# Final normalisation stage: base-row copies and the last two output tiles shared among the Activation, GpSimd and Vector engines

A Trainium2 kernel in raw Bass, reviewed for correctness before it was run.

## The reference

~~~python
import math
import jax
import jax.numpy as jnp
from jax import lax
import numpy as np
D_MODEL = 1024
BATCH = 1
SEQ = 1024
DEPTH = 1
DEC_BATCH = 1
DEC_SEQ = 32
PAST_LEN = 2048
CHUNK = 64
D_MIX = D_MODEL
D_MLSTM = D_MIX // 2
N_MLSTM_HEADS = 4
DH = D_MLSTM // N_MLSTM_HEADS
D_POOL = D_MIX - D_MLSTM
POOL_WINDOWS = (2, 4, 8, 16)
N_POOL_GROUPS = len(POOL_WINDOWS)
D_POOL_GROUP = D_POOL // N_POOL_GROUPS
POOL_STATE = max(POOL_WINDOWS) - 1
D_IN = 4 * D_MLSTM + 2 * N_MLSTM_HEADS + D_POOL
N_EXPERT_GROUPS = 4
EXPERTS_PER_GROUP = 4
N_EXPERTS = N_EXPERT_GROUPS * EXPERTS_PER_GROUP
TOP_K_INNER = 2
D_EXPERT = 512
EPS = 1e-6
M_INIT = -1e30
kernel_name = "hymba_mlstm_multipool_hiermoe_stream_step"
def rmsnorm(x, g):
    xf = x.astype(jnp.float32)
    r = lax.rsqrt(jnp.mean(xf * xf, axis=-1, keepdims=True) + EPS)
    return (xf * r).astype(x.dtype) * g
def mlstm_chunk_step(carry, inp):
    C, n, m = carry
    q, k, v, gi, lf = inp
    L = q.shape[2]
    b = jnp.cumsum(lf, axis=-1)
    causal = jnp.tril(jnp.ones((L, L), dtype=bool))
    log_d = jnp.where(causal, b[..., :, None] - b[..., None, :] + gi[..., None, :], -jnp.inf)
    log_inter = b + m[..., None]
    m_t = jnp.maximum(log_inter, jnp.max(log_d, axis=-1))
    d = jnp.exp(log_d - m_t[..., None])
    inter = jnp.exp(log_inter - m_t)
    s = jnp.einsum('bhtd,bhsd->bhts', q, k) * d
    num = inter[..., None] * jnp.einsum('bhtd,bhdv->bhtv', q, C) + jnp.einsum('bhts,bhsv->bhtv', s, v)
    den = inter * jnp.einsum('bhtd,bhd->bht', q, n) + jnp.sum(s, axis=-1)
    h = num / jnp.maximum(jnp.abs(den), jnp.exp(-m_t))[..., None]
    m_new = m_t[..., -1]
    w_s = jnp.exp(b[..., -1:] - b + gi - m_new[..., None])
    decay = jnp.exp(b[..., -1] + m - m_new)
    C_new = decay[..., None, None] * C + jnp.einsum('bhs,bhsd,bhsv->bhdv', w_s, k, v)
    n_new = decay[..., None] * n + jnp.einsum('bhs,bhsd->bhd', w_s, k)
    return (C_new, n_new, m_new), h
def mlstm_run(q, k, v, gi, lf, C, n, m):
    L = q.shape[2]
    if L <= CHUNK:
        (C, n, m), h = mlstm_chunk_step((C, n, m), (q, k, v, gi, lf))
        return h, C, n, m
    def to_chunks(a):
        a = a.reshape(a.shape[0], a.shape[1], L // CHUNK, CHUNK, *a.shape[3:])
        return jnp.moveaxis(a, 2, 0)
    (C, n, m), hs = lax.scan(mlstm_chunk_step, (C, n, m),
                             (to_chunks(q), to_chunks(k), to_chunks(v), to_chunks(gi), to_chunks(lf)))
    h = jnp.moveaxis(hs, 0, 2).reshape(q.shape)
    return h, C, n, m
def pool_mix(u, buf, pos0, pool_w, pool_scale):
    B, L, _ = u.shape
    full = jnp.concatenate([buf.astype(u.dtype), u], axis=1)
    uf = full.astype(jnp.float32)
    cs = jnp.concatenate([jnp.zeros((B, 1, D_POOL), jnp.float32), jnp.cumsum(uf, axis=1)], axis=1)
    pos = pos0 + jnp.arange(L)
    outs = []
    for g, w in enumerate(POOL_WINDOWS):
        sl = slice(g * D_POOL_GROUP, (g + 1) * D_POOL_GROUP)
        s = cs[:, POOL_STATE + 1:POOL_STATE + 1 + L, sl] - cs[:, POOL_STATE + 1 - w:POOL_STATE + 1 - w + L, sl]
        cnt = jnp.minimum(pos + 1, w).astype(jnp.float32)
        dlt = s / cnt[None, :, None] - uf[:, POOL_STATE:, sl]
        outs.append(jnp.einsum('bld,de->ble', dlt, pool_w[g].astype(jnp.float32)))
    out = jnp.concatenate(outs, axis=-1) * pool_scale.astype(jnp.float32)
    return out.astype(u.dtype), full[:, -POOL_STATE:, :]
def hier_moe(x, w_rg, b_rg, w_re, b_re, w_gate, w_up, w_down):
    B, L, _ = x.shape
    pg = jax.nn.softmax(jnp.einsum('bld,dg->blg', x, w_rg).astype(jnp.float32) + b_rg, axis=-1)
    pg_top, g_idx = lax.top_k(pg, 1)
    le = (jnp.einsum('bld,de->ble', x, w_re).astype(jnp.float32) + b_re).reshape(B, L, N_EXPERT_GROUPS, EXPERTS_PER_GROUP)
    le = jnp.take_along_axis(le, g_idx[..., None], axis=-2)[..., 0, :]
    pe = jax.nn.softmax(le, axis=-1)
    pv, pi = lax.top_k(pe, TOP_K_INNER)
    pv = pv / jnp.sum(pv, axis=-1, keepdims=True)
    inner = jnp.einsum('blk,blke->ble', pv, jax.nn.one_hot(pi, EXPERTS_PER_GROUP, dtype=jnp.float32))
    gates = (pg_top[..., None] * jax.nn.one_hot(g_idx[..., 0], N_EXPERT_GROUPS, dtype=jnp.float32)[..., None]
             * inner[..., None, :]).reshape(B, L, N_EXPERTS).astype(x.dtype)
    y = jnp.zeros_like(x)
    for e in range(N_EXPERTS):
        hid = jax.nn.silu(x @ w_gate[e]) * (x @ w_up[e])
        y = y + gates[..., e:e + 1] * (hid @ w_down[e])
    return y
def trunk_layer(x, C, n, m, buf, pos0, norm1_g, w_in, b_gates, mh_norm_g, pool_w, pool_scale, w_out,
                norm2_g, w_rg, b_rg, w_re, b_re, w_gate, w_up, w_down):
    B, L, _ = x.shape
    H = N_MLSTM_HEADS
    h = rmsnorm(x, norm1_g)
    p = h @ w_in
    def heads(a):
        return a.reshape(B, L, H, DH).transpose(0, 2, 1, 3).astype(jnp.float32)
    q = heads(p[..., 0:D_MLSTM])
    k = heads(p[..., D_MLSTM:2 * D_MLSTM]) * (DH ** -0.5)
    v = heads(p[..., 2 * D_MLSTM:3 * D_MLSTM])
    o = p[..., 3 * D_MLSTM:4 * D_MLSTM].astype(jnp.float32)
    bg = b_gates.astype(jnp.float32)
    gi = (p[..., 4 * D_MLSTM:4 * D_MLSTM + H].astype(jnp.float32) + bg[:H]).transpose(0, 2, 1)
    lf = jax.nn.log_sigmoid(p[..., 4 * D_MLSTM + H:4 * D_MLSTM + 2 * H].astype(jnp.float32) + bg[H:]).transpose(0, 2, 1)
    u = p[..., 4 * D_MLSTM + 2 * H:]
    hm, C, n, m = mlstm_run(q, k, v, gi, lf, C, n, m)
    hm = hm * lax.rsqrt(jnp.mean(hm * hm, axis=-1, keepdims=True) + EPS)
    hm = hm.transpose(0, 2, 1, 3).reshape(B, L, D_MLSTM) * mh_norm_g.astype(jnp.float32) * jax.nn.sigmoid(o)
    hp, buf = pool_mix(u, buf, pos0, pool_w, pool_scale)
    mix = jnp.concatenate([hm.astype(x.dtype), hp], axis=-1)
    x = x + mix @ w_out
    x = x + hier_moe(rmsnorm(x, norm2_g), w_rg, b_rg, w_re, b_re, w_gate, w_up, w_down)
    return x, C, n, m, buf
def setup_inputs(seed: int = 0) -> dict:
    key = jax.random.key(seed)
    ks = jax.random.split(key, 24)
    f32 = jnp.float32
    H = N_MLSTM_HEADS
    def nrm(k, shape, scale):
        return jax.random.normal(k, shape, f32) * scale
    b_gates = jnp.concatenate([nrm(ks[8], (DEPTH, H), 0.1),
                               jnp.linspace(3.0, 6.0, H, dtype=f32)[None, :] + nrm(ks[9], (DEPTH, H), 0.1)], axis=-1)
    return {
        'x_prompt': nrm(ks[0], (BATCH, SEQ, D_MODEL), 1.0),
        'x_sample': nrm(ks[1], (DEC_BATCH, DEC_SEQ, D_MODEL), 1.0),
        'state_mlstm_C': nrm(ks[2], (DEPTH, DEC_BATCH, H, DH, DH), 0.05),
        'state_mlstm_n': nrm(ks[3], (DEPTH, DEC_BATCH, H, DH), 0.05),
        'state_mlstm_m': nrm(ks[4], (DEPTH, DEC_BATCH, H), 1.0),
        'cache_pool': nrm(ks[5], (DEPTH, DEC_BATCH, POOL_STATE, D_POOL), 1.0),
        'norm1_g': 1.0 + nrm(ks[6], (DEPTH, D_MODEL), 0.02),
        'w_in': nrm(ks[7], (DEPTH, D_MODEL, D_IN), D_MODEL ** -0.5),
        'b_gates': b_gates,
        'mh_norm_g': 1.0 + nrm(ks[10], (DEPTH, D_MLSTM), 0.02),
        'pool_w': nrm(ks[11], (DEPTH, N_POOL_GROUPS, D_POOL_GROUP, D_POOL_GROUP), D_POOL_GROUP ** -0.5),
        'pool_scale': 1.0 + nrm(ks[12], (DEPTH, D_POOL), 0.1),
        'w_out': nrm(ks[13], (DEPTH, D_MIX, D_MODEL), D_MIX ** -0.5),
        'norm2_g': 1.0 + nrm(ks[14], (DEPTH, D_MODEL), 0.02),
        'w_router_group': nrm(ks[15], (DEPTH, D_MODEL, N_EXPERT_GROUPS), D_MODEL ** -0.5),
        'b_router_group': nrm(ks[16], (DEPTH, N_EXPERT_GROUPS), 0.01),
        'w_router_expert': nrm(ks[17], (DEPTH, D_MODEL, N_EXPERTS), D_MODEL ** -0.5),
        'b_router_expert': nrm(ks[18], (DEPTH, N_EXPERTS), 0.01),
        'w_gate': nrm(ks[19], (DEPTH, N_EXPERTS, D_MODEL, D_EXPERT), D_MODEL ** -0.5),
        'w_up': nrm(ks[20], (DEPTH, N_EXPERTS, D_MODEL, D_EXPERT), D_MODEL ** -0.5),
        'w_down': nrm(ks[21], (DEPTH, N_EXPERTS, D_EXPERT, D_MODEL), D_EXPERT ** -0.5),
        'norm_f_g': 1.0 + nrm(ks[22], (D_MODEL,), 0.02),
    }
def reference(x_prompt, x_sample, state_mlstm_C, state_mlstm_n, state_mlstm_m, cache_pool,
              norm1_g, w_in, b_gates, mh_norm_g, pool_w, pool_scale, w_out, norm2_g,
              w_router_group, b_router_group, w_router_expert, b_router_expert,
              w_gate, w_up, w_down, norm_f_g):
    B = x_prompt.shape[0]
    H = N_MLSTM_HEADS
    xp, xs = x_prompt, x_sample
    Cp_l, np_l, mp_l, bp_l = [], [], [], []
    Cs_l, ns_l, ms_l, bs_l = [], [], [], []
    for l in range(DEPTH):
        lw = (norm1_g[l], w_in[l], b_gates[l], mh_norm_g[l], pool_w[l], pool_scale[l], w_out[l], norm2_g[l],
              w_router_group[l], b_router_group[l], w_router_expert[l], b_router_expert[l],
              w_gate[l], w_up[l], w_down[l])
        C0 = jnp.zeros((B, H, DH, DH), jnp.float32)
        n0 = jnp.zeros((B, H, DH), jnp.float32)
        m0 = jnp.full((B, H), M_INIT, jnp.float32)
        buf0 = jnp.zeros((B, POOL_STATE, D_POOL), xp.dtype)
        xp, Cp, np_, mp, bp = trunk_layer(xp, C0, n0, m0, buf0, 0, *lw)
        xs, Cs, ns, ms, bs = trunk_layer(xs, state_mlstm_C[l].astype(jnp.float32), state_mlstm_n[l].astype(jnp.float32),
                                         state_mlstm_m[l].astype(jnp.float32), cache_pool[l], PAST_LEN, *lw)
        Cp_l.append(Cp); np_l.append(np_); mp_l.append(mp); bp_l.append(bp)
        Cs_l.append(Cs); ns_l.append(ns); ms_l.append(ms); bs_l.append(bs)
    y_prompt = rmsnorm(xp, norm_f_g)
    y_sample = rmsnorm(xs, norm_f_g)
    return (y_prompt, y_sample,
            jnp.stack(Cp_l), jnp.stack(np_l), jnp.stack(mp_l), jnp.stack(bp_l),
            jnp.stack(Cs_l), jnp.stack(ns_l), jnp.stack(ms_l), jnp.stack(bs_l))
_drawn_inputs = setup_inputs
def setup_inputs(seed=0):
    import zlib
    import numpy as np
    out = dict(_drawn_inputs(seed))
    spreads = {}
    factors = {'mh_norm_g': 3.517,
     'b_router_group': 5.02,
     'b_router_expert': 25.015,
     'norm_f_g': 8.017,
     'norm2_g': 3.296}
    for name, (base, spread) in spreads.items():
        noise = np.random.default_rng([zlib.crc32(name.encode()), seed]).standard_normal(out[name].shape)
        drawn = base * np.exp(spread * noise) if base else spread * noise
        out[name] = jnp.asarray(drawn.astype(out[name].dtype))
    for name, factor in factors.items():
        out[name] = (out[name] * factor).astype(out[name].dtype)
    return out
~~~

## The kernel before

This version passed the check below.

Parts that the change does not touch are left out, as marked.

~~~python
import concourse.bass as bass
from concourse import mybir
from contextlib import ExitStack
def hymba_step(nc, x_prompt, x_sample, state_C, state_n, state_m, cache_pool, norm1_g, w_in, b_gates,
               mh_norm_g, pool_w, pool_scale, w_out, norm2_g, w_rg, b_rg, w_re, b_re,
               w_gate, w_up, w_down, norm_f_g,
               y_prompt, y_sample, C_prompt, n_prompt, m_prompt, pool_prompt,
               C_sample, n_sample, m_sample, pool_sample):
    F32, I32, U32 = mybir.dt.float32, mybir.dt.int32, mybir.dt.uint32
    ALU, ACT, AX = mybir.AluOpType, mybir.ActivationFunctionType, mybir.AxisListType
    P = 128
    D = x_prompt.shape[2]
    SEQ, DEC = x_prompt.shape[1], x_sample.shape[1]
    H, DH = state_C.shape[2], state_C.shape[3]
    DM = H * DH
    NG, GW = pool_w.shape[1], pool_w.shape[2]
    HIST = cache_pool.shape[2]
    DIN = w_in.shape[2]
    NE, FE = w_gate.shape[1], w_gate.shape[3]
    EG = w_rg.shape[2]
    EPG = NE // EG
    EPS = 1e-6
    M_INIT = -1e30
    KD = D // P
    KF = FE // P
    NT = SEQ // P + 1
    LAST = NT - 1
    DECP = 1
    TILE = [0, NT - 1] + list(range(1, NT - 1))
    ROWS = [DEC if t == DECP else P for t in range(NT)]
    START = [TILE[t] * P for t in range(NT)]
    PAIR = P + DEC
    TOK = SEQ + DEC
    V1 = DH + 1
    Q0, K0, V0, O0, G0, U0 = 0, DM, 2 * DM, 3 * DM, 4 * DM, 4 * DM + 2 * H
    NP, RP, NQ = 5, 30, 4
    BLOCK = NP * RP
    PIECE = D // NQ
    MAXB = -(-TOK // BLOCK)
    CAP = MAXB * BLOCK
    SLOTS = ((30, 1), (30, 1), (26, 6), (27, 2), (28, 2), (30, 2))
    NS = sum(n for _, n in SLOTS)
    SIZES = [NP * r for r, n in SLOTS for _ in range(n)] + [BLOCK] * (NE - NS)
    NB = 2 * NE + 1
    assert NB >= NE + max((2 * TOK - m * min(SIZES)) // BLOCK + m for m in range(NE + 1))
    assert CAP >= min(SIZES) + -(-(TOK - min(SIZES)) // BLOCK) * BLOCK
    TABLE = -(-(NE * CAP + 32 * NP) // P) * P
    NR = EG + NE
    YB = ((5, 0, 3), (6, 3, 6), (7, 6, 8))
    GB = (2, 3, 4, 0)
    KH, FH = KD // 2, KF // 2
    ids_d = nc.dram_tensor("ids_d", [TABLE, 2], F32).ap()
    h2_d = nc.dram_tensor("h2_d", [TOK + 1, D], F32).ap()
    ab_d = nc.dram_tensor("ab_d", [2, H, P], F32).ap()
    z_d = nc.dram_tensor("z_d", [TOK + 1, D], F32).ap()
    z_q = z_d.rearrange("t (q d) -> (t q) d", q=NQ)
    ctx = ExitStack()
    with ctx:
        def sb(name, shape, dt=F32):
            return ctx.enter_context(nc.sbuf_tensor(name, shape, dt))
        def sem(name):
            return ctx.enter_context(nc.semaphore(name))
# ... lines 63 to 126 left out
        HM = sb("HM", [P, P])
# ... lines 128 to 132 left out
        slotf = sb("slotf", [P, 2, NT])
        fs = sb("fs", [P, 5, NT + 2])
        idraw = sb("idraw", [P, NP, 2])[:, :, :]
        idt = sb("idt", [P, NP], I32)[:, :]
        slots = sb("slots", [P, 2, NT], I32)
        RS = sorted(set(r for r, _ in SLOTS))
# ... lines 139 to 141 left out
        NEAR = 4096.0
# ... lines 143 to 151 left out
        off = 2 * KD * FE + KF * D
        xg = wout[:, 0:2, :].rearrange("p a b -> p (a b)")[:, 0:NP * PIECE].rearrange("p (a d) -> p a d", a=NP)
        xgT = wout[:, 2:4, :].rearrange("p a b -> p (a b)")[:, 0:KD * NP * 32].rearrange(
            "p (k a i) -> p k a i", k=KD, a=NP)
        yrow = wout[:, 4:6, :].rearrange("p a b -> p (a b)")[:, 0:NP * PIECE].rearrange("p (a d) -> p a d", a=NP)
        hid = win[:, off:off + KF * BLOCK].rearrange("p (k n) -> p k n", k=KF)
        off += KF * BLOCK
# ... lines 159 to 168 left out
        frow = win[:, off:off + 4].bitcast(I32).rearrange("p (a n) -> p a n", n=2)
        off += 4
        xgS = win[:, off:off + KD * NP * 32].rearrange("p (k a i) -> p k a i", k=KD, a=NP)
        assert off + KD * NP * 32 <= 15 * D
        PICKED = (LAST - 1, LAST)
        xp = [win[:, (15 + i) * D:(16 + i) * D].rearrange("p (k f) -> p k f", k=KD) for i in range(2)]
        xg1 = win[:, 17 * D:17 * D + NP * PIECE].rearrange("p (a d) -> p a d", a=NP)
        pick = [win[:, 19 * D + i * BLOCK:19 * D + (i + 1) * BLOCK].rearrange("p (a i) -> p a i", a=NP) for i in range(2)]
        PICKB = ((2, 0, 3), (3, 3, 6), (0, 6, 8))
        yb = [win[:, t * D:(t + 1) * D] for t in range(NT)]
        fb = [win[:, (15 + i) * D:(16 + i) * D] for i in range(2)]
        fy = [win[:, (17 + i) * D:(18 + i) * D] for i in range(2)]
        scrap = win[:, 19 * D:20 * D]
        FROWS = ((NP - 1) * RP, RP)
        FBANK = ((5, 6), (7, 1))
        nfg = wout[:, 6, :]
        GROUPS = (range(0, 2), range(2, 5), range(5, NT))
        xa = [xn[:, :], xn2[:, :]] + [m[:, :, :].rearrange("p k t -> p (k t)")[:, 0:D] for m in (hT, h2T, mixT)]
        xa += [xbuf[:, t % 4, :] for t in range(NT - 4, NT)]
        B = [ctx.enter_context(nc.psum_tensor(f"bank{i}", [P, 512], F32)) for i in range(8)]
        def bank(i, rows, a, b):
            return B[i][0:rows, 0:a * b].rearrange("p (a b) -> p a b", a=a)
        x_in = [sem(f"x_in{i}") for i in range(4)]
        names = ["win_v", "win_o", "win_q", "win_k", "win_gu", "wout_in", "g1_in", "ident_ready", "small_in", "late_in", "ids_zeroed", "h2_filled",
                 "consts", "pool_step", "act_step", "dve_step",
                 "rs0", "xn_ready", "xT_done", "hT_ready", "v_done", "v_ready", "o_done", "eo_ready",
                 "sig_ready", "q_done", "q_ready", "k_done", "k_ready", "g_read", "gz_ready",
                 "gexp", "gu1", "gln", "gl_ready", "gT_done", "gT_read", "scan_ready", "hexp",
                 "hmT_done", "hmt_ready", "dec4_ready", "dec_done", "dcy_ready", "ab_out", "ab_in", "d_ready", "st_done",
                 "p_ready", "pt_ready", "kt_done", "kw_ready", "num_done", "upd_done", "nsb_ready",
                 "state_ready", "hv_ready", "hs0", "hm_ready", "hmt2_done", "mixa_ready", "u_done",
                 "u_ready", "dlt_ready", "pm_done", "mixb_ready", "out0_done", "out_done", "x1_ready", "rs20",
                 "xn2_ready", "x1_stored", "h2_stored", "h2T_done", "h2T_ready", "lo_done", "lgT_ready", "lg_done",
                 "lo_read", "rexp_in", "rexp", "route_ready", "rank_done", "rank_read", "slot_ready",
                 "scat0", "scat1", "hist_done", "hist_ready", "ul_ready", "ulT_done", "ul_out", "nT_done", "nT_out",
                 "stores", "table_ready"]
        S = {n: sem(n) for n in names}
        gathered = sem("gathered")
        first = [sem(f"first{c}") for c in range(NP)]
        z_rows = [sem(f"z_rows{t}") for t in range(NT)]
        y_out, y_last = sem("y_out"), sem("y_last")
        last_done, base_in = sem("last_done"), sem("base_in")
        mixed, fs1, fo_ready = sem("mixed"), sem("fs1"), sem("fo_ready")
        rolled, y_gated, added = sem("rolled"), sem("y_gated"), sem("added")
        fid_in, f_step = sem("fid_in"), sem("f_step")
        xp_ready, pick_ready, picked = sem("xp_ready"), sem("pick_ready"), sem("picked")
        turned, base_scaled = sem("turned"), sem("base_scaled")
        w_loaded = [sem(f"w_loaded{c}") for c in range(6)]
        ids_in, carried = sem("ids_in"), sem("carried")
        xt_raw, gx_ready = sem("xt_raw"), sem("gx_ready")
        gu_half, gu_done = sem("gu_half"), sem("gu_done")
        silu_ready, hid_ready, d0_used = sem("silu_ready"), sem("hid_ready"), sem("d0_used")
        dn_done, y_ready = sem("dn_done"), sem("y_ready")
        fs0, yo_ready, nf_in = sem("fs0"), sem("yo_ready"), sem("nf_in")
        def hT_of(t, k):
            return hT[:, k, P:PAIR] if t == DECP else hT[:, k, 0:P]
        def m_before(t):
            return m0p[:, :] if t == 0 else m0s[:, :] if t == DECP else mfin[:, (TILE[t] - 1) % 2:(TILE[t] - 1) % 2 + 1]
# ... lines 227 to 229 left out
        PAIRED = ((4, 0), (6, 1), (2, 5))
# ... lines 231 to 243 left out
        OG = (DM + 2 * H) // 2
# ... lines 245 to 249 left out
        SMALL, LATE = 6, 8
        @block.sync
        def _(sp):
# ... lines 253 to 283 left out
            sp.dma_start(ids_d.rearrange("(p n) a -> p n a", p=P), empty[:, :, :]).then_inc(S["ids_zeroed"], 16)
            for rows in (h2_d, z_d):
                sp.dma_start(rows[TOK, :].rearrange("(p n) -> p n", p=P), wr[:, 0, NR:NR + D // P]).then_inc(S["ids_zeroed"], 16)
            load_x(3)
            def load_gate_up(e, half):
                for n, (dst, src) in enumerate(((wg, w_gate), (wu, w_up))):
                    sp.dma_start(dst[:, half * KH:(half + 1) * KH, :],
                                 src[0, bass.ds(e, 1), :, :].rearrange(
# ... lines 292 to 298 left out
            def spread_a(t):
                R = ROWS[t]
# ... lines 301 to 307 left out
            for t in range(NT):
                R = ROWS[t]
# ... lines 310 to 317 left out
                after(sp, "x1_ready", 2 * (t + 1))
                for q in range(NQ):
                    sp.dma_start(z_d[START[t]:START[t] + R, q * PIECE:(q + 1) * PIECE].rearrange("p (m i) -> p m i", m=KD),
                                 xbuf[0:R, t % 4, :].rearrange("p (m q i) -> p m q i", m=KD, q=NQ)[:, :, q, :]
                                 ).then_inc(S["x1_stored"], 16)
                after(sp, "xn2_ready", t + 1)
# ... lines 324 to 326 left out
                if t + 4 < NT:
                    after(sp, "x1_stored", 16 * NQ * (t + 1))
                    after(sp, "h2T_done", t + 1)
                    load_x(t + 4)
# ... lines 331 to 350 left out
            after(sp, "stores", 16 * 8)
            sp.dma_start(nfg, norm_f_g.rearrange("(a d) -> a d", a=1).broadcast_to([P, D])).then_inc(nf_in, 16)
            sp.wait_ge(added, 16 * NP * (sooner + 2))
            for t in range(NT):
                sp.dma_start(xa[t][0:ROWS[t], :], z_d[START[t]:START[t] + ROWS[t], :]).then_inc(z_rows[t], 16)
            after(sp, "stores", 16 * 8)
        @block.gpsimd
        def _(pool):
# ... lines 359 to 367 left out
            pool.wait_ge(S["ident_ready"], 1)
            link(g.memset(empty[:, :, 0], float(NQ * TOK)))
            link(g.memset(empty[:, :, 1], 0.0))
            link(g.memset(ones[:, :], 1.0))
# ... lines 372 to 382 left out
            link(g.memset(ulast[:, 0], 0.0))
            for q in range(NQ):
                link(g.memset(qf[32 * q:32 * q + 32, :], float(q)))
            link(g.iota(ioi[:, :], pattern=[[1, 64]], base=0, channel_multiplier=0))
# ... lines 387 to 394 left out
            for c, r in enumerate(RS):
                link(g.tensor_scalar(past[:, c, 0:1], fs[:, 3, 0:1], float(r), float(NQ * TOK), ALU.is_ge, ALU.mult))
                link(g.tensor_tensor(past[:, c, 0:1], past[:, c, 0:1], qf[:, :], ALU.add))
            g.memset(pad[:, :], 0.0).then_inc(S["consts"], 1)
            def carry_wait():
                g.tensor_tensor(pad[:, 1:2], pad[:, 0:1], pad[:, 0:1], ALU.mult).then_inc(carried, 1)
            def pool_mean(t):
                R = ROWS[t]
# ... lines 403 to 416 left out
                if t > 0:
                    after(pool, "pm_done", t)
                for n, (s, o) in enumerate(((sA, 14), (sB, 12), (sA, 8), (sB, 0))):
                    link(g.tensor_scalar(dlt[:, n, 0:R], s[:, n, o:o + R], 1.0 / (2 << n), None, ALU.mult))
                if t == 0:
                    for n, (s, o) in enumerate(((sA, 14), (sB, 12), (sA, 8), (sB, 0))):
                        link(g.tensor_tensor(dlt[:, n, 0:16], s[:, n, o:o + 16], inv0[:, n, :], ALU.mult))
                g.tensor_tensor(dlt[:, :, 0:R], dlt[:, :, 0:R], cur[:, :, HIST:HIST + R],
                                ALU.subtract).then_inc(S["dlt_ready"], 1)
                pool.wait_ge(S["dlt_ready"], t + 1)
            def causal(t):
                R = ROWS[t]
# ... lines 429 to 431 left out
            def scatter(t):
                R = ROWS[t]
                after(pool, "slot_ready", t + 1)
                for n, name in enumerate(("scat0", "scat1")):
                    g.indirect_dma_start(out=ids_d, out_offset=bass.IndirectOffsetOnAxis(
                        ap=slots[0:R, n, t:t + 1].bitcast(U32), axis=0),
                        in_=ent[0:R, n, t, :], in_offset=None).then_inc(S[name], 16)
                for name in ("scat0", "scat1"):
                    after(pool, name, 16 * (t + 1))
            h2_q = h2_d.rearrange("t (q d) -> (t q) d", q=NQ)
            def gather_tokens(to, dst=xg):
                for c in range(NP):
# ... lines 444 to 446 left out
            def load_ids(row):
                src = ids_d[bass.ds(row, 32 * NP), :].rearrange("(i a) n -> i (a n)", a=NP)
                pool.dma_start(idraw.rearrange("p a n -> p (a n)"), src.unsqueeze(0).broadcast_to([NQ, 32, 2 * NP])
                               ).then_inc(ids_in, 16)
            def add_quarter(keep=True):
# ... lines 452 to 480 left out
            def scatter_rows():
                for c in range(NP):
                    g.indirect_dma_start(out=z_q, out_offset=bass.IndirectOffsetOnAxis(ap=idp[:, c:c + 1].bitcast(U32), axis=0),
                                         in_=yrow[:, c, :], in_offset=None, compute_op=ALU.add,
                                         bounds_check=NQ * TOK - 1, oob_is_err=False).then_inc(added, 16)
            def add_block(k, r, n, first=False):
                if not first:
# ... lines 488 to 530 left out
            fetch_block(3, 6)
            after(pool, "x1_stored", 16 * NQ * NT)
            def turn(k, r, first=False):
                load_ids(row_of(k + 3))
# ... lines 535 to 537 left out
            k0 = 2
            for c, (r, count) in enumerate(SLOTS[1:]):
                end = sooner + 1 if c == len(SLOTS) - 2 else k0 + count
                with pool.Fori(k0, end) as k:
# ... lines 542 to 546 left out
            for a in range(NP):
                i, at = (0, a * RP) if a < NP - 1 else (1, 0)
                pool.dma_start(fid[at:at + RP, i, :], pieces[a]).then_inc(fid_in, 16)
            pool.wait_ge(carried, 7 * sooner + 13)
            add_block(sooner + 2, RP, 7 * sooner + 13)
            pool.wait_ge(fid_in, 16 * NP)
            f = [0]
            def flink(ins):
                f[0] += 1
                ins.then_inc(f_step, 1)
                pool.wait_ge(f_step, f[0])
            flink(g.tensor_scalar(fcol[:, :, 0], fid[:, :, 0], 1.0 / NQ, None, ALU.mult))
            flink(g.tensor_scalar(fcol[:, :, 1], fcol[:, :, 0], float(SEQ), float(4 * SEQ), ALU.is_lt, ALU.mult))
            flink(g.tensor_tensor(fcol[:, :, 1], fcol[:, :, 1], fcol[:, :, 0], ALU.add))
            flink(g.tensor_scalar(fcol[:, :, 1], fcol[:, :, 1], -float(SEQ), None, ALU.add))
            flink(g.tensor_copy(frow, fcol))
            pool.wait_ge(added, 16 * NP * (sooner + 2))
            carry_wait()
            for i, n in enumerate(FROWS):
                g.indirect_dma_start(out=fb[i][0:n, :], out_offset=None, in_=z_d, in_offset=bass.IndirectOffsetOnAxis(
                    ap=frow[0:n, i, 0:1].bitcast(U32), axis=0)).then_inc(base_in, 16)
            for t in range(NT):
                R = ROWS[t]
                pool.wait_ge(yo_ready, t + 1)
                dst = y_prompt[0, START[t]:START[t] + R, :] if t != DECP else y_sample[0, :, :]
                pool.dma_start(dst, yb[t][0:R, :]).then_inc(y_out, 16)
            pool.wait_ge(y_out, 16 * NT)
            for at, i in enumerate((1, 0)):
                n = FROWS[i]
                pool.wait_ge(fo_ready, at + 1)
                stand(2 + i)
                for c, (dst, rows) in enumerate(((y_prompt[0], SEQ), (y_sample[0], DEC))):
                    g.indirect_dma_start(out=dst, out_offset=bass.IndirectOffsetOnAxis(
                        ap=frow[0:n, i, c:c + 1].bitcast(U32), axis=0), in_=fy[i][0:n, :], in_offset=None,
                        bounds_check=rows - 1, oob_is_err=False).then_inc(y_last, 16)
            pool.wait_ge(y_last, 16 * 4)
        @block.scalar
        def _(act):
            step = [0]
# ... lines 586 to 589 left out
            a = nc.scalar
            def rsqrt_start(src, rows, c, n, scale, done):
                link(a.activation(sm[0:rows, c:c + n], src, ACT.Ln, bias=epst[0:rows, :], scale=scale))
                a.activation(sm[0:rows, c + n:c + 2 * n], sm[0:rows, c:c + n], ACT.Exp, scale=-0.5).then_inc(S[done], 1)
            def norm_in(t):
                R = ROWS[t]
# ... lines 596 to 600 left out
            def v_out(t):
                R, b = ROWS[t], t % 2
                after(act, "v_done", t + 1)
                if t == DECP:
                    for h in range(H):
                        last = a.activation(vaug[0:R, b, h, 0:DH], B[turn_a(t)][R * h:R * h + R, 0:DH], ACT.Copy)
                    last.then_inc(S["v_ready"], 1)
                    return
                a.activation(vaug[0:R, b, :, 0:DH], bank(turn_a(t), R, H, DH), ACT.Copy).then_inc(S["v_ready"], 1)
            def o_out(t):
                R, b = ROWS[t], t % 2
                after(act, "o_done", t + 1)
                if t == DECP:
                    w = (DM + 2 * H) // H
                    a.activation(sig[:, b, 0:w], B[turn_b(t)][:, 0:w], ACT.Exp, scale=-1.0).then_inc(S["eo_ready"], 1)
                    return
                if t >= 2:
                    after(act, "hm_ready", t - 1)
                a.activation(sig[0:R, b, 0:OG], B[turn_b(t)][0:R, 0:OG], ACT.Exp, scale=-1.0)
                a.activation(sig[0:R, b, OG:DM], B[turn_g(t)][0:R, 0:DM - OG], ACT.Exp, scale=-1.0
                             ).then_inc(S["eo_ready"], 1)
            def decay_matrix(t):
                R = ROWS[t]
# ... lines 624 to 628 left out
            def route_exps(t):
                R = ROWS[t]
# ... lines 631 to 633 left out
            def q_k_pair():
                for which, (dst, name, scale) in enumerate(((qT, "q", 1.0), (kT, "k", DH ** -0.5))):
                    after(act, name + "_done", 2)
                    for t in (0, DECP):
                        R, b = ROWS[t], t % 2
                        a.activation(dst[:, b, 0:3, 0:R], pair_of(which, t, 0), ACT.Copy, scale=scale)
                        a.activation(dst[:, b, 3:4, 0:R], pair_of(which, t, 1), ACT.Copy, scale=scale
                                     ).then_inc(S[name + "_ready"], 1)
            def u_pair():
                after(act, "u_done", 2)
                for t in (0, DECP):
                    R, b = ROWS[t], t % 2
                    a.activation(ubuf[:, b, 0:3, HIST:HIST + R], pair_of(2, t, 0), ACT.Copy)
                    a.activation(ubuf[:, b, 3:4, HIST:HIST + R], pair_of(2, t, 1), ACT.Copy).then_inc(S["u_ready"], 1)
            def q_k(t):
                R, b = ROWS[t], t % 2
                after(act, "q_done", t + 1)
                a.activation(qT[:, b, :, 0:R], bank(turn_a(t), P, H, R), ACT.Copy).then_inc(S["q_ready"], 1)
                after(act, "k_done", t + 1)
                a.activation(kT[:, b, :, 0:R], bank(turn_b(t), P, H, R), ACT.Copy, scale=DH ** -0.5).then_inc(S["k_ready"], 1)
            def gates_u(t):
                R, b = ROWS[t], t % 2
                after(act, "gz_ready", t + 1)
                a.activation(sm[0:R, 60:64], sm[0:R, 56:60], ACT.Exp, scale=-1.0).then_inc(S["gexp"], 1)
                after(act, "gu1", t + 1)
                a.activation(sm[0:R, 68:72], sm[0:R, 64:68], ACT.Ln).then_inc(S["gln"], 1)
# ... lines 660 to 665 left out
                after(act, "dlt_ready", t)
                a.activation(ubuf[:, b, :, HIST:HIST + R], bank(turn_a(t), P, NG, R), ACT.Copy).then_inc(S["u_ready"], 1)
            def head_norm(t):
                R = ROWS[t]
# ... lines 670 to 673 left out
            def head_exps(t):
                R = ROWS[t]
                mprev = m_before(t)
                after(act, "scan_ready", t + 1)
                a.activation(HM[32:32 + H, 0:R], A4[:, 0:R], ACT.Exp, bias=mprev)
                a.activation(HM[64:64 + H, 0:R], mrun[:, t % 2, 0:R], ACT.Exp, scale=-1.0)
                a.activation(HM[96:96 + H, 0:R], HM[0:H, 0:R], ACT.Exp, bias=A4[:, R - 1:R])
                a.activation(dec1[:, :], A4[:, R - 1:R], ACT.Exp, bias=mprev).then_inc(S["hexp"], 1)
            def mix_a(t):
                R = ROWS[t]
                after(act, "hmt2_done", t + 1)
                a.activation(mixT[:, 0:H, 0:R], bank(4, P, H, R), ACT.Copy).then_inc(S["mixa_ready"], 1)
            def norm_2(t):
                R = ROWS[t]
# ... lines 688 to 692 left out
                if t in PICKED:
                    a.activation(xp[t - PICKED[0]], xbuf[:, t % 4, :].rearrange("p (f k) -> p k f", k=KD), ACT.Copy
                                 ).then_inc(xp_ready, 1)
            act.dma_start(g1[:, :], norm1_g[0, :].rearrange("(k p) -> p k", p=P), allow_slow_non_contiguous=True).then_inc(S["g1_in"], 16)
# ... lines 697 to 700 left out
            for i in range(NT + 2):
                if i == NT:
# ... lines 703 to 706 left out
                    norm_2(LAST)
                    continue
                if i + 1 < NT and i != 1:
                    norm_in(i + 1)
# ... lines 711 to 735 left out
            for n in range(2):
                last = a.activation(uout[:, n, :], B[4 + n][0:HIST, :], ACT.Copy)
            last.then_inc(S["ul_out"], 1)
            after(act, "nT_done", 1)
            a.activation(gt[:, :, :], B[6][0:H, 0:2 * P].rearrange("p (a b) -> p a b", a=2), ACT.Copy
                         ).then_inc(S["nT_out"], 1)
            after(act, "state_ready", NT)
# ... lines 743 to 746 left out
            after(act, "nT_out", 1)
            for n, no in enumerate((n_prompt, n_sample)):
                act.dma_start(no[0, 0], gt[:, n, :]).then_inc(S["stores"], 16)
            after(act, "ul_out", 1)
# ... lines 751 to 754 left out
                n = NP * r
                for f in range(KF):
                    act.wait_ge(gu_done, 4 * j + (f + 1))
                    act.wait_ge(hid_ready, 4 * j + max(f - 1, 0))
                    a.activation(sgl[:, f % 2, 0:n], B[GB[f]][:, 0:n], ACT.Silu).then_inc(silu_ready, 1)
            j0 = 1
            for r, count in SLOTS:
                with act.Fori(j0, j0 + count) as j:
                    expert(j, r)
                j0 += count
            after(act, "table_ready", 1)
            nblocks = act.value_load(tabi[0:1, 2 * (NB + 1):2 * (NB + 1) + 1], min_val=NE, max_val=NB)
            with act.Fori(NS + 1, nblocks + 1) as j:
                expert(j, RP)
            act.preload_act_table_set("natural_log_exp_and_others")
            for group in GROUPS:
                c0, c1 = group[0], group[-1] + 1
                for t in group:
                    R = ROWS[t]
                    act.wait_ge(z_rows[t], 16)
                    link(a.activation(scrap[0:R, :], xa[t][0:R, :], ACT.Square, accum_out=fs[0:R, 0, t:t + 1]))
                link(a.activation(fs[:, 1, c0:c1], fs[:, 0, c0:c1], ACT.Ln, bias=epst[:, :], scale=1.0 / D))
                a.activation(fs[:, 2, c0:c1], fs[:, 1, c0:c1], ACT.Exp, scale=-0.5).then_inc(fs0, 1)
            for at, i in enumerate((1, 0)):
                n = FROWS[i]
                act.wait_ge(mixed, at + 1)
                link(a.activation(scrap[0:n, :], fy[i][0:n, :], ACT.Square, accum_out=fs[0:n, 0, NT + i:NT + i + 1]))
            link(a.activation(fs[:, 1, NT:NT + 2], fs[:, 0, NT:NT + 2], ACT.Ln, bias=epst[:, :], scale=1.0 / D))
            a.activation(fs[:, 2, NT:NT + 2], fs[:, 1, NT:NT + 2], ACT.Exp, scale=-0.5).then_inc(fs1, 1)
        @block.vector
        def _(dve):
            step = [0]
            def link(ins):
                step[0] += 1
                ins.then_inc(S["dve_step"], 1)
                dve.wait_ge(S["dve_step"], step[0])
            v = nc.vector
            def wide(x, shape):
                return x.unsqueeze(2).broadcast_to(shape)
            def newton(rows, ss, y0, c, n, scale):
                t1, t2 = sm[0:rows, c:c + n], sm[0:rows, c + n:c + 2 * n]
                link(v.tensor_scalar(t1, ss, scale, EPS, ALU.mult, ALU.add))
                link(v.tensor_tensor(t2, y0, y0, ALU.mult))
                link(v.tensor_tensor(t2, t2, t1, ALU.mult))
# ... lines 799 to 801 left out
            def norm_x(t):
                R = ROWS[t]
# ... lines 804 to 807 left out
            def h_evac(t):
                R = ROWS[t]
# ... lines 810 to 817 left out
            def h2_evac(t):
                R = ROWS[t]
# ... lines 820 to 841 left out
            def mix_start(t):
                R = ROWS[t]
# ... lines 844 to 855 left out
            def partial_logits(t):
                R = ROWS[t]
                after(dve, "lo_done", t + 1)
                v.tensor_copy(lgT[:, 0:R], B[7][:, 0:R]).then_inc(S["lgT_ready"], 1)
            def logits(t):
                R = ROWS[t]
# ... lines 862 to 871 left out
            def routing(t):
                R = ROWS[t]
# ... lines 874 to 888 left out
                v.tensor_tensor(rt[0:R, 29:30], m2, m1, ALU.subtract).then_inc(S["rexp_in"], 1)
                for n, o in enumerate((oh1, oh2)):
                    link(v.tensor_tensor(oh[0:R, t, n, :].rearrange("p (g e) -> p g e", e=EPG),
                                         wide(goh, [R, EG, EPG]), o.unsqueeze(1).broadcast_to([R, EG, EPG]), ALU.mult))
# ... lines 893 to 912 left out
            def first_rows():
                dve.wait_ge(base_scaled, 1)
                after(dve, "out_done", NT)
                for n, (b, k0, k1) in enumerate(PICKB):
                    dve.wait_ge(picked, n + 1)
                    for k in range(k0, k1):
                        at = B[b][:, (k - k0) * BLOCK:(k - k0 + 1) * BLOCK].rearrange("p (a i) -> p a i", a=NP)
                        v.scalar_tensor_tensor(out=xgT[:, k, :, 0:RP], in0=at, scalar=g2m[:, k:k + 1], in1=xgS[:, k, :, 0:RP],
                                               op0=ALU.mult, op1=ALU.add).then_inc(gx_ready, 1)
            def places(t):
                R = ROWS[t]
# ... lines 924 to 934 left out
            def numerators(t):
                R = ROWS[t]
# ... lines 937 to 950 left out
            def gate_logs(t):
                R = ROWS[t]
# ... lines 953 to 968 left out
            def gate_read(t):
                R = ROWS[t]
# ... lines 971 to 1012 left out
            def mix_b(t):
                R = ROWS[t]
# ... lines 1015 to 1018 left out
            def residual(t):
                R = ROWS[t]
# ... lines 1021 to 1032 left out
            def norm_x1(t):
                R = ROWS[t]
# ... lines 1035 to 1059 left out
            for i in range(NT + 2):
                if i == NT:
# ... lines 1062 to 1074 left out
                    norm_x1(LAST)
                    continue
                if i + 1 < NT and i != 1:
                    norm_x(i + 1)
# ... lines 1079 to 1124 left out
            NJ = NB + 1
# ... lines 1126 to 1176 left out
            def y_window(b, n, r):
                at = B[b][:, 0:n * NP * r]
                return bass.AP(at.tensor, at.offset, [list(at.ap[0]), [NP * r, n], [r, NP], [1, 32]])
            for signal, credit in ((hid_ready, 4), (y_ready, 3)):
                dve.sem_inc(signal, credit)
# ... lines 1182 to 1186 left out
            def results(j, r, n_added):
                if n_added is not None:
                    dve.wait_ge(added, 16 * NP * n_added)
                for n, (b, m0, m1) in enumerate(YB):
                    dve.wait_ge(dn_done, 3 * j + (n + 1))
                    v.transpose(yrow[:, :, 32 * m0:32 * m1].rearrange("p a (m i) -> p m a i", i=32),
                                y_window(b, m1 - m0, r)).then_inc(y_ready, 1)
            def gate_rows(j):
                dve.wait_ge(y_ready, 3 * j + 3)
                dve.wait_ge(rolled, j + 2)
                v.tensor_tensor(yrow, yrow, ents[3][:, :, 1:2].broadcast_to([P, NP, PIECE]), ALU.mult).then_inc(y_gated, 1)
            products(1, SLOTS[0][0])
            gather_turn(1)
# ... lines 1200 to 1213 left out
            with dve.Fori(NS + 1, nblocks) as j:
# ... lines 1215 to 1217 left out
                results(j, RP, j - 1)
                gate_rows(j)
            def rstd(c0, c1):
                y0, t1, t2 = fs[:, 2, c0:c1], fs[:, 3, c0:c1], fs[:, 4, c0:c1]
                link(v.tensor_scalar(t1, fs[:, 0, c0:c1], 1.0 / D, EPS, ALU.mult, ALU.add))
                link(v.tensor_tensor(t2, y0, y0, ALU.mult))
                link(v.tensor_tensor(t2, t2, t1, ALU.mult))
                link(v.tensor_scalar(t2, t2, -0.5, 1.5, ALU.mult, ALU.add))
                link(v.tensor_tensor(t1, t2, y0, ALU.mult))
            def normed(dst, src, R, c):
                for q in range(NQ):
                    dq, wq = (x.rearrange("p (m q i) -> p m q i", m=KD, q=NQ)[:, :, q, :] for x in (dst[0:R, :], nfg[0:R, :]))
                    sq = src[0:R, q * PIECE:(q + 1) * PIECE].rearrange("p (m i) -> p m i", m=KD)
                    out = v.scalar_tensor_tensor(out=dq, in0=sq, scalar=fs[0:R, 3, c:c + 1], in1=wq, op0=ALU.mult, op1=ALU.mult)
                return out
            def outputs(n):
                group = GROUPS[n]
                dve.wait_ge(fs0, n + 1)
                rstd(group[0], group[-1] + 1)
                for t in group:
                    normed(yb[t], xa[t], ROWS[t], t).then_inc(yo_ready, 1)
            def add_last(i, c, n_done):
                n, cols = FROWS[i], slice(c * (D // 2), (c + 1) * (D // 2))
                dve.wait_ge(last_done, n_done)
                return v.scalar_tensor_tensor(out=fy[i][0:n, cols], in0=B[FBANK[i][c]][0:n, :], scalar=fid[0:n, i, 1:2],
                                              in1=fy[i][0:n, cols], op0=ALU.mult, op1=ALU.add)
            products(nblocks, RP)
            dve.wait_ge(base_in, 16 * 2)
            for i, n in enumerate(FROWS):
                for q in range(NQ):
                    link(v.tensor_copy(fy[i][0:n, :].rearrange("p (m q i) -> p m q i", m=KD, q=NQ)[:, :, q, :],
                                       fb[i][0:n, q * PIECE:(q + 1) * PIECE].rearrange("p (m i) -> p m i", m=KD)))
            dve.wait_ge(nf_in, 16)
            outputs(0)
            add_last(1, 0, 1)
            add_last(1, 1, 1).then_inc(mixed, 1)
            outputs(1)
            add_last(0, 0, 2)
            add_last(0, 1, 3).then_inc(mixed, 1)
            outputs(2)
            dve.wait_ge(fs1, 1)
            rstd(NT, NT + 2)
            for i in (1, 0):
                n = FROWS[i]
                v.scalar_tensor_tensor(out=fy[i][0:n, :], in0=fy[i][0:n, :], scalar=fs[0:n, 3, NT + i:NT + i + 1],
                                       in1=nfg[0:n, :], op0=ALU.mult, op1=ALU.mult).then_inc(fo_ready, 1)
        @block.tensor
        def _(pe):
            def mm(out, lhsT, rhs, first=True, last=True):
                return nc.tensor.matmul(out, lhsT, rhs, start=first, stop=last)
            def transposed(b, src, rows, name, n=4, sems=S):
                for k in range(n):
                    ins = nc.tensor.transpose(bank(b, P, n, rows)[:, k], src[:, k * P:(k + 1) * P], ident[0:rows, 0:rows])
                if name:
                    ins.then_inc(S[name], 1)
            def x_transposes(t):
                R = ROWS[t]
# ... lines 1275 to 1285 left out
            def h2_transposes(t):
                R = ROWS[t]
# ... lines 1288 to 1296 left out
            def four_by(b, t, k, c, w):
                R = ROWS[t]
# ... lines 1299 to 1302 left out
            def values(t, part=range(KD)):
                R = ROWS[t]
# ... lines 1305 to 1311 left out
            def o_and_gates(t):
                R = ROWS[t]
# ... lines 1314 to 1325 left out
            def cols_by(b, t, c, name, part=range(4)):
                R = ROWS[t]
# ... lines 1328 to 1390 left out
            def gate_transposes(t):
                R = ROWS[t]
# ... lines 1393 to 1398 left out
            def pool_mix(t):
                R = ROWS[t]
# ... lines 1401 to 1414 left out
            def out_of_pool(t, i):
                R = ROWS[t]
# ... lines 1417 to 1433 left out
            def head_transposes(t):
                R = ROWS[t]
# ... lines 1436 to 1440 left out
            def out_of_heads(t):
                R = ROWS[t]
# ... lines 1443 to 1447 left out
            def router(t):
                R = ROWS[t]
# ... lines 1450 to 1457 left out
            def router_sums(t):
                R = ROWS[t]
                after(pe, "lgT_ready", t + 1)
                mm(B[7][0:R, P:P + NR], lgT[:, 0:R], stk[:, :]).then_inc(S["lg_done"], 1)
            def ranks(t):
                R = ROWS[t]
# ... lines 1464 to 1608 left out
            def gate_up(j, r):
                N = NP * r
# ... lines 1611 to 1625 left out
            def expert(j, r):
                N = NP * r
# ... lines 1628 to 1640 left out
            PE_ONLY, HEAD = [mybir.EngineType.PE], {mybir.EngineType.PE: 0}
# ... lines 1642 to 1665 left out
_INS = ['x_prompt', 'x_sample', 'state_mlstm_C', 'state_mlstm_n', 'state_mlstm_m', 'cache_pool', 'norm1_g', 'w_in',
        'b_gates', 'mh_norm_g', 'pool_w', 'pool_scale', 'w_out', 'norm2_g', 'w_router_group', 'b_router_group',
        'w_router_expert', 'b_router_expert', 'w_gate', 'w_up', 'w_down', 'norm_f_g']
def kernel(**inputs):
# ... lines 1670 to 1675 left out
    for name in _INS:
        a = _np.ascontiguousarray(inputs[name])
        arrays[f"in_{name}"] = a
        args.append(nc.dram_tensor(f"in_{name}", a.shape, _mybir.dt.from_np(a.dtype), kind="ExternalInput").ap())
# ... lines 1680 to 1685 left out
    for i, shape in enumerate(shapes):
        args.append(nc.dram_tensor(f"out_{i}", shape, _mybir.dt.float32, kind="ExternalOutput").ap())
# ... lines 1688 to 1691 left out
~~~

## The change

The change takes work off the Vector engine at the tail of the kernel. The Activation engine now reorders the gathered base rows from `fb` into `fy`. For the last two token tiles it also multiplies by the per-row reciprocal norm while undoing the quarter layout, and GpSimd then applies the final norm weight in place before storing. The Vector engine computes the norms of the third group early and signals them with `norm_ready`, so the shared tiles can proceed while it adds the last expert block.

~~~diff
--- before.py
+++ after.py
@@ -180,8 +180,9 @@
         fy = [win[:, (17 + i) * D:(18 + i) * D] for i in range(2)]
         scrap = win[:, 19 * D:20 * D]
         FROWS = ((NP - 1) * RP, RP)
         FBANK = ((5, 6), (7, 1))
+        SHARED = (NT - 2, NT - 1)
         nfg = wout[:, 6, :]
         GROUPS = (range(0, 2), range(2, 5), range(5, NT))
         xa = [xn[:, :], xn2[:, :]] + [m[:, :, :].rearrange("p k t -> p (k t)")[:, 0:D] for m in (hT, h2T, mixT)]
         xa += [xbuf[:, t % 4, :] for t in range(NT - 4, NT)]
@@ -207,8 +208,9 @@
         first = [sem(f"first{c}") for c in range(NP)]
         z_rows = [sem(f"z_rows{t}") for t in range(NT)]
         y_out, y_last = sem("y_out"), sem("y_last")
         last_done, base_in = sem("last_done"), sem("base_in")
+        base_ready, norm_ready, scaled, weighed = sem("base_ready"), sem("norm_ready"), sem("scaled"), sem("weighed")
         mixed, fs1, fo_ready = sem("mixed"), sem("fs1"), sem("fo_ready")
         rolled, y_gated, added = sem("rolled"), sem("y_gated"), sem("added")
         fid_in, f_step = sem("fid_in"), sem("f_step")
         xp_ready, pick_ready, picked = sem("xp_ready"), sem("pick_ready"), sem("picked")
@@ -566,9 +568,15 @@
                 g.indirect_dma_start(out=fb[i][0:n, :], out_offset=None, in_=z_d, in_offset=bass.IndirectOffsetOnAxis(
                     ap=frow[0:n, i, 0:1].bitcast(U32), axis=0)).then_inc(base_in, 16)
             for t in range(NT):
                 R = ROWS[t]
-                pool.wait_ge(yo_ready, t + 1)
+                if t in SHARED:
+                    at = t - SHARED[0] + 1
+                    pool.wait_ge(scaled, at)
+                    g.tensor_tensor(yb[t][0:R, :], yb[t][0:R, :], nfg[0:R, :], ALU.mult).then_inc(weighed, 1)
+                    pool.wait_ge(weighed, at)
+                else:
+                    pool.wait_ge(yo_ready, t + 1)
                 dst = y_prompt[0, START[t]:START[t] + R, :] if t != DECP else y_sample[0, :, :]
                 pool.dma_start(dst, yb[t][0:R, :]).then_inc(y_out, 16)
             pool.wait_ge(y_out, 16 * NT)
             for at, i in enumerate((1, 0)):
@@ -766,16 +774,28 @@
             nblocks = act.value_load(tabi[0:1, 2 * (NB + 1):2 * (NB + 1) + 1], min_val=NE, max_val=NB)
             with act.Fori(NS + 1, nblocks + 1) as j:
                 expert(j, RP)
             act.preload_act_table_set("natural_log_exp_and_others")
-            for group in GROUPS:
+            def natural(x, rows):
+                return x[0:rows, :].rearrange("p (m q i) -> p q m i", m=KD, q=NQ)
+            def quarters(x, rows):
+                return x[0:rows, :].rearrange("p (q m i) -> p q m i", m=KD, q=NQ)
+            for n, group in enumerate(GROUPS):
                 c0, c1 = group[0], group[-1] + 1
                 for t in group:
                     R = ROWS[t]
                     act.wait_ge(z_rows[t], 16)
                     link(a.activation(scrap[0:R, :], xa[t][0:R, :], ACT.Square, accum_out=fs[0:R, 0, t:t + 1]))
                 link(a.activation(fs[:, 1, c0:c1], fs[:, 0, c0:c1], ACT.Ln, bias=epst[:, :], scale=1.0 / D))
                 a.activation(fs[:, 2, c0:c1], fs[:, 1, c0:c1], ACT.Exp, scale=-0.5).then_inc(fs0, 1)
+                if n == 1:
+                    act.wait_ge(base_in, 16 * 2)
+                    for i, rows in enumerate(FROWS):
+                        a.activation(natural(fy[i], rows), quarters(fb[i], rows), ACT.Copy).then_inc(base_ready, 1)
+            act.wait_ge(norm_ready, 1)
+            for t in SHARED:
+                a.activation(natural(yb[t], ROWS[t]), quarters(xa[t], ROWS[t]), ACT.Copy, scale=fs[0:ROWS[t], 3, t:t + 1]
+                             ).then_inc(scaled, 1)
             for at, i in enumerate((1, 0)):
                 n = FROWS[i]
                 act.wait_ge(mixed, at + 1)
                 link(a.activation(scrap[0:n, :], fy[i][0:n, :], ACT.Square, accum_out=fs[0:n, 0, NT + i:NT + i + 1]))
@@ -1229,30 +1249,32 @@
                     dq, wq = (x.rearrange("p (m q i) -> p m q i", m=KD, q=NQ)[:, :, q, :] for x in (dst[0:R, :], nfg[0:R, :]))
                     sq = src[0:R, q * PIECE:(q + 1) * PIECE].rearrange("p (m i) -> p m i", m=KD)
                     out = v.scalar_tensor_tensor(out=dq, in0=sq, scalar=fs[0:R, 3, c:c + 1], in1=wq, op0=ALU.mult, op1=ALU.mult)
                 return out
+            def norms(n):
+                dve.wait_ge(fs0, n + 1)
+                rstd(GROUPS[n][0], GROUPS[n][-1] + 1)
             def outputs(n):
-                group = GROUPS[n]
-                dve.wait_ge(fs0, n + 1)
-                rstd(group[0], group[-1] + 1)
-                for t in group:
+                for t in GROUPS[n]:
+                    if t in SHARED:
+                        continue
                     normed(yb[t], xa[t], ROWS[t], t).then_inc(yo_ready, 1)
             def add_last(i, c, n_done):
                 n, cols = FROWS[i], slice(c * (D // 2), (c + 1) * (D // 2))
                 dve.wait_ge(last_done, n_done)
                 return v.scalar_tensor_tensor(out=fy[i][0:n, cols], in0=B[FBANK[i][c]][0:n, :], scalar=fid[0:n, i, 1:2],
                                               in1=fy[i][0:n, cols], op0=ALU.mult, op1=ALU.add)
             products(nblocks, RP)
-            dve.wait_ge(base_in, 16 * 2)
-            for i, n in enumerate(FROWS):
-                for q in range(NQ):
-                    link(v.tensor_copy(fy[i][0:n, :].rearrange("p (m q i) -> p m q i", m=KD, q=NQ)[:, :, q, :],
-                                       fb[i][0:n, q * PIECE:(q + 1) * PIECE].rearrange("p (m i) -> p m i", m=KD)))
             dve.wait_ge(nf_in, 16)
+            norms(0)
             outputs(0)
+            norms(1)
+            outputs(1)
+            dve.wait_ge(base_ready, 2)
             add_last(1, 0, 1)
             add_last(1, 1, 1).then_inc(mixed, 1)
-            outputs(1)
+            norms(2)
+            v.memset(fs[:, 4, 0:1], 0.0).then_inc(norm_ready, 1)
             add_last(0, 0, 2)
             add_last(0, 1, 3).then_inc(mixed, 1)
             outputs(2)
             dve.wait_ge(fs1, 1)
~~~

## The check

The check is the build for the chip, then a run in the instruction-level simulator with its race detector on. The run must end, and the outputs must be finite and agree with the reference within bounds. The ways it can end:

A. it passes
B. a data race: two accesses to the same memory (SBUF, PSUM or DRAM) that nothing orders, a PSUM bank conflict among them
C. a semaphore race: a wait that different increments can meet, or an increment or clear that is not ordered with a wait and can change what the wait sees
D. deadlock or hang: instructions wait on each other for ever, whether the build finds the cycle, the simulator stops, or the run times out
E. NaN or inf turns up in an output or on the way
F. wrong values: finite, but they differ from the reference by more than the check allows
G. a read of memory that was never written or still holds another tile's data, or an access out of bounds
H. the build refuses the kernel: no space, an operand or instruction that the hardware rules do not allow, or a check of the builder such as low-precision accumulation
I. the chip stops the program with an error

## The review, before the run

With NT = 9, `SHARED` is (7, 8) and `GROUPS` is 0–1, 2–4, 5–8. D = 1024, KD = 8, KF = 4, FE = 512.

**Counts.**
- `yo_ready` now rises 7 times (tiles 0–6). Pool waits for at most 7, because tiles 7 and 8 wait on `scaled` 1 and 2.
- `weighed` reaches 1 then 2, and each store follows its own wait.
- `base_in` reaches 32 from two gathers, and `base_ready` reaches 2.
- Each new semaphore has one incrementing engine.

**Deadlock.** ACT gives `fs0` = 2, waits `base_in`, gives `base_ready`, then `fs0` = 3, then waits `norm_ready`. DVE consumes these in the same order. Pool issues the base gathers before any `yo_ready` or `scaled` wait. No cycle.

**fb, fy, fid.** ACT reads `fb` after `base_in`, and DVE adds into `fy` after `base_ready` 2. DVE used to reach `fid` through its own `base_in` wait. Now the order runs Pool's `fid_in`, `base_in`, ACT, `base_ready`. `fy` covers old `xg1` space, whose uses end well before the `added` wait that precedes the gathers.

**fs and nfg.** `rstd` ends in a linked instruction, so column 3 is complete before the `norm_ready` memset. That memset overwrites only dead scratch. Pool reads `nfg` after `scaled`, which follows `norm_ready`, which follows DVE's `nf_in` wait.

**Layout.** `natural` and `quarters` both give [R, 4, 8, 32]. The mapping q·256 + m·32 + i to m·128 + q·32 + i is the one in `normed`. The arithmetic is `(x*rstd)*g`, as before. A per-partition scale on `ACT.Copy` is a small build risk, since the Copy calls shown use only constants.

**yb against the expert weights: the least trusted place.** `yb[t]` is `win[:, t*D:(t+1)*D]`. The expert weights fill the front of the same tensor: `off = 2 * KD * FE + KF * D` is 12·D.
- Gate and up take 4·D each and down takes 4·D. The natural order puts `wd` at 8·D to 12·D.
- The old code supports this. It wrote `yb[0..1]` before any `last_done` wait and `yb[2..4]` after only the first, so `wd` is unlikely to lie there.
- `yb[7]` is then in the up weights, which are dead once DVE has passed `products(nblocks, RP)`.
- `yb[8]` is columns 8·D to 9·D, which is `wd[:, 0, :]`.

The last block's down product reads `wd` as a matmul operand into banks `FBANK = ((5, 6), (7, 1))`. `last_done` 1 covers the 30-row piece. Values 2 and 3 cover the two halves of the 120-row piece.

Before the change, `outputs(2)` wrote `yb[8]` after `add_last(0, 1, 3)`, so PE had finished with `wd`. Now ACT writes `yb[8]` after `act.wait_ge(norm_ready, 1)`. DVE raises `norm_ready` before `add_last(0, 0, 2)`, when it has waited only for `last_done` 1.

ACT has no other wait on the last block's down matmuls. `z_rows` follows `added` for block `sooner + 2`, and the last block is not scattered. So PE reads of `wd[:, 0, :]` for the 120-row piece are unordered with ACT's write.

The escape is a PE loop with k outermost over all four outputs. Every k = 0 read would then precede `last_done` 1. That loop is not shown. The old interleaving, with `outputs(1)` between `last_done` 1 and 2, suggests that substantial PE work for the 120-row piece remains after 1, so a row-piece-outer order is likelier.

Chances: A 0.27, B 0.60, C 0.01, D 0.02, E 0.01, F 0.03, G 0.01, H 0.04, I 0.01.

Forecast: B

## The result

The version failed with a data race.

~~~text
RaceCondition: Single-core race (core 0)
WRITE(win) without proper synchronization with prior op READ(win) which is PE instruction #3291, but this WRITE is only synchronized with PE instructions through #3290.
Prior Instruction I-8116 :  PE Matmult out=[dt.float32@bank5_set:[[512, 120], [1, 512]]] in=[dt.float32@win_set+8192:[[20544, 128], [1, 512]], dt.float32@win_set+12288:[[20544, 128], [1, 120]]] start_tensor_calc=True stop_tensor_calc=False tile_size=(128, 128) tile_position=(0, 0) 
Current Instruction I-2391 : ACT Activation out=[dt.float32@win_set+8192:[[20544, 128], [32, 4], [128, 8], [1, 32]]] in=[dt.float32@xbuf_set:[[4096, 128], [1, 1024]], 0, dt.float32@fs_set+41:[[55, 128], [1, 1]], 0] func=ActivationFunctionType.Copy  update:S[scaled]++1
~~~

## The repair

A later version passed the same check. Against the failing version:

~~~diff
--- before.py
+++ after.py
@@ -175,19 +175,20 @@
         xg1 = win[:, 17 * D:17 * D + NP * PIECE].rearrange("p (a d) -> p a d", a=NP)
         pick = [win[:, 19 * D + i * BLOCK:19 * D + (i + 1) * BLOCK].rearrange("p (a i) -> p a i", a=NP) for i in range(2)]
         PICKB = ((2, 0, 3), (3, 3, 6), (0, 6, 8))
         yb = [win[:, t * D:(t + 1) * D] for t in range(NT)]
         fb = [win[:, (15 + i) * D:(16 + i) * D] for i in range(2)]
         fy = [win[:, (17 + i) * D:(18 + i) * D] for i in range(2)]
         scrap = win[:, 19 * D:20 * D]
         FROWS = ((NP - 1) * RP, RP)
         FBANK = ((5, 6), (7, 1))
-        SHARED = (NT - 2, NT - 1)
+        SHARED = (NT - 3, NT - 2)
+        STORED = tuple(range(NT - 4)) + (NT - 3, NT - 4, NT - 2, NT - 1)
         nfg = wout[:, 6, :]
         GROUPS = (range(0, 2), range(2, 5), range(5, NT))
         xa = [xn[:, :], xn2[:, :]] + [m[:, :, :].rearrange("p k t -> p (k t)")[:, 0:D] for m in (hT, h2T, mixT)]
         xa += [xbuf[:, t % 4, :] for t in range(NT - 4, NT)]
         B = [ctx.enter_context(nc.psum_tensor(f"bank{i}", [P, 512], F32)) for i in range(8)]
         def bank(i, rows, a, b):
             return B[i][0:rows, 0:a * b].rearrange("p (a b) -> p a b", a=a)
         x_in = [sem(f"x_in{i}") for i in range(4)]
         names = ["win_v", "win_o", "win_q", "win_k", "win_gu", "wout_in", "g1_in", "ident_ready", "small_in", "late_in", "ids_zeroed", "h2_filled",
@@ -561,27 +562,27 @@
             flink(g.tensor_scalar(fcol[:, :, 1], fcol[:, :, 0], float(SEQ), float(4 * SEQ), ALU.is_lt, ALU.mult))
             flink(g.tensor_tensor(fcol[:, :, 1], fcol[:, :, 1], fcol[:, :, 0], ALU.add))
             flink(g.tensor_scalar(fcol[:, :, 1], fcol[:, :, 1], -float(SEQ), None, ALU.add))
             flink(g.tensor_copy(frow, fcol))
             pool.wait_ge(added, 16 * NP * (sooner + 2))
             carry_wait()
             for i, n in enumerate(FROWS):
                 g.indirect_dma_start(out=fb[i][0:n, :], out_offset=None, in_=z_d, in_offset=bass.IndirectOffsetOnAxis(
                     ap=frow[0:n, i, 0:1].bitcast(U32), axis=0)).then_inc(base_in, 16)
-            for t in range(NT):
+            for t in STORED:
                 R = ROWS[t]
                 if t in SHARED:
                     at = t - SHARED[0] + 1
                     pool.wait_ge(scaled, at)
                     g.tensor_tensor(yb[t][0:R, :], yb[t][0:R, :], nfg[0:R, :], ALU.mult).then_inc(weighed, 1)
                     pool.wait_ge(weighed, at)
                 else:
-                    pool.wait_ge(yo_ready, t + 1)
+                    pool.wait_ge(yo_ready, t + 1 - sum(1 for x in SHARED if x < t))
                 dst = y_prompt[0, START[t]:START[t] + R, :] if t != DECP else y_sample[0, :, :]
                 pool.dma_start(dst, yb[t][0:R, :]).then_inc(y_out, 16)
             pool.wait_ge(y_out, 16 * NT)
             for at, i in enumerate((1, 0)):
                 n = FROWS[i]
                 pool.wait_ge(fo_ready, at + 1)
                 stand(2 + i)
                 for c, (dst, rows) in enumerate(((y_prompt[0], SEQ), (y_sample[0], DEC))):
                     g.indirect_dma_start(out=dst, out_offset=bass.IndirectOffsetOnAxis(
~~~

## Which parts matter

Each of these was run through the same check:

- only the part of the repair at lines 184 to 184 (from `SHARED = (NT - 2, NT - 1)`) of the failing version: deadlocked ("DeadlockException: Deadlock detected! / simulate(): machine quiescent with 5 timeline(s) still parked — deadlock: /   core 0 I-1560: parked on SemWait { wait: SyncWait { sync_type: semaphore, id: 254, ant_name: Some("yo_ready"), wait_mode: sem_ge_imm, wait_value: Some(9), wait_reg: None }, receive_overhead_ns: 8 }")
- only the part of the repair at lines 578 to 578 (from `pool.wait_ge(yo_ready, t + 1)`) of the failing version: failed with a data race, as before
- the repair without its part at lines 570 to 570 (from `for t in range(NT):`) of the failing version: passed the check
- the repair without its part at lines 578 to 578 (from `pool.wait_ge(yo_ready, t + 1)`) of the failing version: deadlocked ("DeadlockException: Deadlock detected! / simulate(): machine quiescent with 5 timeline(s) still parked — deadlock: /   core 0 I-1560: parked on SemWait { wait: SyncWait { sync_type: semaphore, id: 254, ant_name: Some("yo_ready"), wait_mode: sem_ge_imm, wait_value: Some(9), wait_reg: None }, receive_overhead_ns: 8 }")

## Why

The fault is the write to `yb[8]` on the Activation engine, in the loop `for t in SHARED:`, whose only shown tie to the last block's down matmuls is `act.wait_ge(norm_ready, 1)`. With NT = 9, `SHARED = (NT - 2, NT - 1)` is (7, 8).

The tool message places the pair:
- **The write.** Its output starts at `win_set+8192`. That is 8·D with D = 1024, so it is `yb[8]`. Its scale is `fs_set+41`. `fs` has rows of 11, and 3·11 + 8 = 41, so this is `fs[..., 3, 8:9]`, tile 8. It updates `scaled`.
- **The read.** PE #3291 reads 512 columns at the same `win_set+8192`, and 120 columns at `win_set+12288`, into bank 5. Offset 12288 is `2 * KD * FE + KF * D`, the start of `hid`. `FBANK` gives bank 5 to the 120-row piece of the last expert block. This matmul has start set and stop unset, so it opens the accumulation.

Tile 8's output row therefore lies over down weights that PE still needs.

DVE runs `add_last(1, 0, 1)`, `add_last(1, 1, 1)`, `norms(2)`, and then the memset that raises `norm_ready`. Of the `last_done` values it has by then waited for 1 and no higher. ACT learns of PE's progress on these matmuls through that chain. The message says it reaches #3290, and the read is the next instruction. Number 3290 is very likely the matmul that carries `last_done` 1, but the PE loop is left out and the message does not say so.

Before the change, `yb[8]` was written by DVE in `outputs(2)`, after `add_last(0, 1, 3)`. DVE's program order therefore carried the wait for `last_done` 3. Moving the write to ACT dropped that order.

**The repair.** `SHARED = (NT - 3, NT - 2)` makes the shared tiles 6 and 7. Tile 8 returns to DVE, where `outputs(2)` follows the wait for `last_done` 3. That restores a real order, so it is a cure. It also leaves ACT's writes to `yb[6]` and `yb[7]` without a wait for `last_done` 2 or 3, and the check accepts them.

The second needed line is `pool.wait_ge(yo_ready, t + 1 - sum(1 for x in SHARED if x < t))`. With tiles 6 and 7 skipped, DVE raises `yo_ready` for tiles 0–5 and 8, seven times. Pool's old wait at tile 8 asks for 9. In the run with `SHARED` alone, the waiter is the last trip of Pool's store loop. The only source of increments is DVE's `outputs` calls, which end at 7 with nothing left to raise the semaphore. This is a shortfall in the count, not a cycle, and the message names `yo_ready` with `wait_value: Some(9)`. The new expression gives 9 − 2 = 7.

The wait line alone changes nothing: with (7, 8) shared, no unshared tile follows a shared one, so every wait keeps its value and the race stays. In the failing version that line was correct for its own `SHARED`.

`for t in STORED` has nothing to do with the fault, since the repair without it passed. It only stores tile 6 before tile 5.

Raising `norm_ready` after `add_last(0, 1, 3)` should also order the pair, at the cost of the overlap; not run. The evidence does not show the `last_done` increments in the PE code, nor whether values would have come out wrong.

## On a chip

On a chip it could do harm: the Trainium skill's architecture overview says the engines run in parallel and synchronise only through semaphores, so ACT could overwrite part of the down weights before PE reads them, which would put wrong sums into the 120-row piece of the last block. Whether ACT would win that race in practice depends on timing that nothing shown measures.

## The review in hindsight

The review was right on both the letter and the place. The deciding step was to compare what DVE had waited for at the old write with what it has waited for at the new signal: "DVE raises `norm_ready` before `add_last(0, 0, 2)`, when it has waited only for `last_done` 1." It had already found by arithmetic that `yb[8]` starts at 8·D, inside the region of the expert weights, and it argued from the natural order of the weights, with the positions of the old writes as support, that the down weights begin there.

It named an escape, a PE loop with k outermost, and kept 0.27 for a pass. The message closes it: the unordered read is the opening matmul of the 120-row piece, directly after the last PE instruction ACT is ordered behind.

Its other claims held as far as the runs go. `yb[7]` was judged safe, and the repaired version still lets ACT write it and passes. The doubt about a per-partition scale on `ACT.Copy` did not come true, since the kernel built.

## What to carry to other kernels

When a write moves from one engine to another, list every wait the old engine had passed by that line and, for each that guards memory the write touches, check that the new engine waits for it too, itself or through a signal raised after it. Do this first for buffers that overlay memory another engine still reads, and work out the overlay in column offsets. When some trips of a producer loop are skipped, recount every wait on its semaphore: a value such as `t + 1` stays right only while no unskipped trip follows a skipped one.
